# A change to a kernel

A Trainium2 kernel in Tile. Each change is traced through the code before it is run; then its result is given, and at the end why.

## The inputs

From the reference program:

~~~python
D_MODEL = 1024
BATCH = 1
SEQ = 512
DEPTH = 2
CHUNK = 64
N_META = 16
N_HEADS = 8
N_KV_HEADS = 2
HEAD_DIM = 128
KV_GROUP = N_HEADS // N_KV_HEADS
ATTN_WIDTH = N_HEADS * HEAD_DIM
IDX_HEADS = 8
IDX_DIM = 64
TOPK_MAX = 256
Q_BLOCK = 64
ROPE_THETA = 10000.0
RNN_WIDTH = D_MODEL
RNN_BLOCKS = 8
RNN_BLOCK_DIM = RNN_WIDTH // RNN_BLOCKS
RNN_CONV = 4
LRU_C = 8.0
CONV_WIDTH = D_MODEL
CONV_KERNEL = 31
D_FF = -(-8 * D_MODEL // (3 * 256)) * 256
N_BRANCH = 3
NORM_EPS = 1e-6
IN_SPLITS = (
    N_HEADS * HEAD_DIM,
    N_KV_HEADS * HEAD_DIM,
    N_KV_HEADS * HEAD_DIM,
    IDX_HEADS * IDX_DIM,
    IDX_DIM,
    IDX_HEADS,
    RNN_WIDTH,
    RNN_WIDTH,
    2 * CONV_WIDTH,
    N_BRANCH * D_MODEL,
)
IN_WIDTH = sum(IN_SPLITS)
DEPTH_2 = 1
GRID_W = 64
HEAD_DIM_2 = 64
ATTN_W = N_HEADS * HEAD_DIM_2
NA_WIN_H = 8
NA_WIN_W = 16
SSM_W = 512
SSM_GROUP = 16
SSM_GROUPS = SSM_W // SSM_GROUP
SSM_STATE = 64
N_DIR = 2
DT_MIN = 1e-3
DT_MAX = 1e-1
LAMBDA_RE_MAX = -1e-4
def setup_inputs(seed=0):
    out = dict(first_inputs(seed))
    for name, value in second_inputs(seed + 1).items():
        if name != "x":
            out[name + "_2"] = value
    return out
def setup_inputs(seed=0):
    import zlib
    import numpy as np
    out = dict(_drawn_inputs(seed))
    spreads = {}
    factors = {'mix_norm_g': 4.162,
     'q_norm_g': 8.0,
     'k_norm_g': 8.0,
     'rnn_ba': 8.0,
     'rnn_bx': 8.0,
     'conv_dw_b': 4.627,
     'conv_ln_g': 7.586,
     'conv_ln_b': 8.0,
     'ffn_norm_g': 4.947,
     'ffn1_norm_2': 4.015,
     'mix_norm_2': 6.203,
     'na_rpb_2': 64.0,
     'ssm_lam_re_2': 64.0,
     'ssm_lam_im_2': 38.976,
     'ssm_log_dt_2': 41.424,
     'ssm_b_re_2': 55.72,
     'ssm_b_im_2': 55.424,
     'ssm_c_re_2': 55.44,
     'ssm_c_im_2': 55.184,
     'ssm_glu_b_2': 200.0,
     'ffn2_norm_2': 15.692,
     'ple_norm_2': 200.0,
     'ple_w_gate_2': 29.28,
     'p_2': 7.408,
     'ple_w_proj_2': 7.397}
    for name, (base, spread) in spreads.items():
        noise = np.random.default_rng([zlib.crc32(name.encode()), seed]).standard_normal(out[name].shape)
        drawn = base * np.exp(spread * noise) if base else spread * noise
        out[name] = __import__('jax').numpy.asarray(drawn.astype(out[name].dtype))
    for name, factor in factors.items():
        out[name] = (out[name] * factor).astype(out[name].dtype)
    return out
~~~

## The kernel

This version passes the check below. Parts that the changes do not touch are left out, as marked.

~~~python
# ... lines 1 to 6 stand in the diff
from concourse import mybir
from concourse._compat import with_exitstack
import concourse._compat as _compat
def _warn_once_fixed(msg, *args, **kwargs):
    kwargs.pop("level", None)
_compat.warn_once_per_call_stack = _warn_once_fixed
# ... lines 13 to 22 left out
OP = mybir.AluOpType
PSUM = bass.MemoryType.PSUM
DRAM = bass.MemoryType.DRAM
D = 1024
KB = 8
S = 512
NM = 16
T1 = S + NM
# ... lines 31 to 33 left out
HD = 128
NH = 8
QTILES = [(0, 80, 80), (80, 128, 208), (208, 128, 336), (336, 128, 464), (464, 64, 528)]
KBLK = [(0, 128), (128, 128), (256, 128), (384, 128), (512, 16)]
IDX_SCALE = (8 ** -0.5) * (64 ** -0.5)
# ... lines 39 to 44 stand in the diff
    def tables(n, dim):
        inv = np.power(f(10000.0), -np.arange(0, dim, 2, dtype=f) / f(dim)).astype(f)
        ang = (np.arange(n, dtype=f)[:, None] * inv[None, :]).astype(f)
        return np.cos(ang).T.astype(f), np.sin(ang).T.astype(f)
    c, s = tables(T1, 128)
    ca = np.concatenate([c, c], 0)
    sa = np.concatenate([-s, s], 0)
    c, s = tables(T1, 64)
# ... lines 53 to 61 left out
    for ty, (c0, k0) in enumerate(((0, 0), (16, 8), (48, 32))):
# ... lines 63 to 77 left out
def segs(n):
    return [(0, 264), (264, 264)] if n == 528 else [(0, n)]
def v2(ap, n):
    return ap.rearrange("p (a t) -> p a t", a=2) if n == 528 else ap
class Net:
# ... lines 83 to 90 left out
        self.ps = P("ps", 1, space=PSUM)
# ... lines 92 to 94 left out
        self.pm = self.pmx.enter_context(tc.tile_pool(name="m1", bufs=1))
# ... lines 96 to 98 left out
    def tl(self, pool, shape, dt, tag, bufs):
        self.uid += 1
        return pool.tile(shape, dt, tag=tag, name=f"{tag}{self.uid}", bufs=bufs)
    TAGS1 = {"br": (T1, 16), "cv": (T1 + 30, 9), "L": (T1 + 3, 8), "S": (T1, 5), "r": (T1 + 3, 2)}
    TAGS2 = {"br": (S, 16), "X": (S, 16), "S": (S, 7)}
    def big(self, tag, dt=F32):
        if tag == "n":
            return self.tl(self.pn, [128, T1], dt, "n", 16)
        w, b = self.tags[tag]
        return self.tl(self.pm, [128, w], dt, tag, b)
    def mm(self):
        return self.tl(self.ps, [128, 2, 512], F32, "mm", 2)
    def pss(self):
        return self.tl(self.ps, [128, 512], F32, "s", 3)
# ... lines 113 to 123 left out
    def run_low(self, g, d):
        with self.low(d):
            for _ in g:
                pass
# ... lines 128 to 144 left out
        for key, ap, k0, kb, c0, w, perm in chunks:
# ... lines 146 to 148 left out
        self.raw = {}
        self.nload = self.nsplit = self.npc = 0
        self.ready = {}
    def _load(self):
        key, ap, k0, kb, c0, w, perm = self.chunks[self.nload]
        raw = self.tl(self.pw, [128, 8, 128], F32, "raw", RAW)
        src = ap[k0 * 128:(k0 + kb) * 128, c0:c0 + w].rearrange("(k p) c -> p k c", p=128)
        self.nc.sync.dma_start(raw[:, :kb, :w], src)
        self.raw[self.nload] = raw
        self.nload += 1
    def _split(self):
        nc = self.nc
        key, ci, kb, m0, w, perm = self.pieces[self.nsplit]
        while self.nload <= ci:
            self._load()
        raw = self.raw[ci]
        hi = self.tl(self.pw, [128, 8, 128], F32R, "whi", HI)
        lo = self.tl(self.pw, [128, 8, 128], F32R, "wlo", LO)
        if perm:
            for h in range(2):
                src = raw[:, :, m0 + 64 * h:m0 + 64 * h + 64].rearrange("p k (a d) -> p k a d", a=2)
                dst = lambda t: t.rearrange("p k (a h d) -> p k a h d", a=2, h=2)[:, :, :, h]
                nc.scalar.activation(dst(hi), src, AF.Copy)
                nc.vector.tensor_tensor(dst(lo), src, dst(hi).bitcast(F32), op=OP.subtract)
        else:
            src = raw[:, :kb, m0:m0 + w]
            nc.scalar.activation(hi[:, :kb, :w], src, AF.Copy)
            nc.vector.tensor_tensor(lo[:, :kb, :w], src, hi[:, :kb, :w].bitcast(F32), op=OP.subtract)
        self.ready[self.nsplit] = (hi, lo, kb, w)
        self.nsplit += 1
        while self.nload < min(len(self.chunks), ci + RAW):
            self._load()
    def piece(self, key):
        with self.hot(400 if self.npc else 0):
            while self.nsplit < min(self.npc + AHEAD, len(self.pieces)):
                self._split()
        assert self.pieces[self.npc][0] == key, (self.pieces[self.npc][0], key)
        r = self.ready.pop(self.npc)
# ... lines 187 to 205 stand in the diff
    def split(self, src, n, tag, scale=None):
        nc = self.nc
        th, tl = tag if isinstance(tag, tuple) else (tag, tag)
        hi, lo = self.big(th, F32R), self.big(tl, F32R)
        if scale is None:
            nc.scalar.activation(hi[:, :n], src, AF.Copy)
            nc.vector.tensor_tensor(lo[:, :n], src, hi[:, :n].bitcast(F32), op=OP.subtract)
        else:
            if isinstance(scale, float):
                nc.scalar.activation(hi[:, :n], src, AF.Copy, scale=scale)
            else:
                nc.scalar.activation(hi[:, :n], src, AF.Identity, scale=scale)
            nc.vector.scalar_tensor_tensor(lo[:, :n], src, scale, hi[:, :n].bitcast(F32),
                                           op0=OP.mult, op1=OP.subtract)
        return hi, lo
    def rsqrt(self, v, y, t):
        nc = self.nc
# ... lines 223 to 232 stand in the diff
        p = self.pss()
        for i in range(nb):
            w = min(128, n - 128 * i)
            nc.tensor.matmul(p[:w, i:i + 1], acc[:, 128 * i:128 * i + w], self.ones[:, 0:1],
                             start=True, stop=True)
        st = self.tl(self.pc, [128, 3, 8], F32, "tst", 2)
        v, y, t = st[:, 0, :nb], st[:, 1, :nb], st[:, 2, :nb]
        nf = n // 128
        if nf < nb:
            nc.vector.memset(v, 1.0)
            w = n - 128 * nf
            nc.vector.tensor_scalar(v[:w, nf:nb], p[:w, nf:nb], scale, EPS, op0=OP.mult, op1=OP.add)
        nc.vector.tensor_scalar(v[:, :nf], p[:, :nf], scale, EPS, op0=OP.mult, op1=OP.add)
        self.rsqrt(v, y, t)
        return y, st
    def bcast_row(self, y, n, out):
        nc = self.nc
        nb = -(-n // 128)
        for i0 in range(0, nb, 4):
            p = self.pss()
            c0, c1 = 128 * i0, min(n, 128 * (i0 + 4))
# ... lines 254 to 258 left out
    def second_pool(self):
        self.pmx.close()
        self.pmx = ExitStack()
        self.pm = self.pmx.enter_context(self.tc.tile_pool(name="m2", bufs=1, reuse_waits="tile"))
        self.tags = self.TAGS2
    def norm_new(self, n, gcol, tags, otag="n"):
        nm = type("Nm", (), {})()
        nm.n, nm.g, nm.tags, nm.otag = n, gcol, tags, otag
        nm.hg, nm.src = [], []
        nm.acc = None
        return nm
    def norm_feed(self, nm, h, hg=None):
# ... lines 271 to 274 left out
        if nm.acc is None:
            nm.acc = self.tl(self.pn, [128, T1], F32, "acc", 1)
            nc.scalar.activation(nm.acc[:, :n], h[:, :n], AF.Square)
        else:
            sq = self.big("S")
            nc.scalar.activation(sq[:, :n], h[:, :n], AF.Square)
            nc.vector.tensor_tensor(nm.acc[:, :n], nm.acc[:, :n], sq[:, :n], op=OP.add)
    def norm_stat(self, nm):
        nm.y, _ = self.token_stat(nm.acc, nm.n, 1.0 / D)
        nm.R = self.tl(self.pn, [128, T1], F32, "R", 1)
        nm.out = []
    def norm_rows(self, nm):
        self.bcast_row(nm.y, nm.n, nm.R)
    def norm_hooks(self, nm):
        return [lambda: self.norm_stat(nm), lambda: self.norm_rows(nm)]
# ... lines 290 to 296 stand in the diff
    def setup(self):
        nc, a, pc = self.nc, self.a, self.pc
        T = lambda shape, dt, name: pc.tile(shape, dt, tag=name, name=name, bufs=1)
        self.ident = T([128, 128], F32, "ident")
        nc.sync.dma_start(self.ident, a["c_ident"])
# ... lines 302 to 304 left out
        nc.vector.memset(self.omean, 1.0 / D)
    def load_x(self, nm):
        nc, a = self.nc, self.a
        xt = []
        for hf in range(2):
            for i in range(4):
                t = self.big("cv" if hf == 0 else "L")
# ... lines 312 to 314 left out
            if hf == 0:
                ms = [self.big("cv") for _ in range(2)]
# ... lines 317 to 322 stand in the diff
                                self.ident[:16, :16])
        for k in range(KB):
            p = self.pss()
            for i in range(4):
                nc.tensor.transpose(p[:, 128 * i:128 * i + 128], xt[4 * (k // 4) + i][:, 128 * (k % 4):128 * (k % 4) + 128],
# ... lines 328 to 334 stand in the diff
        nc = self.nc
        eng = eng or nc.gpsimd
        out = {}
        total = sum(ap.shape[0] * (ap.shape[1] // 128) for _, ap in rows)
        dst = self.pc.tile([128, total], F32, tag=name, name=name, bufs=1)
        flat = []
        c = 0
        for key, ap in rows:
            kb = ap.shape[1] // 128
            n = ap.shape[0] * kb
            out[key] = dst[:, c:c + n]
            flat.append((ap.rearrange("r (k p) -> (r k) p", p=128), n, c))
            c += n
        i0 = 0
        while i0 < total:
            w = min(128, total - i0)
            st = self.tl(self.pn, [128, 128], F32, "pstage", 1)
            for ap, n, c in flat:
                lo, hi = max(c, i0), min(c + n, i0 + w)
# ... lines 354 to 399 left out
    def rnn_rate(self, pr, pool):
        nc = self.nc
        lam = pr["rnn_lambda"]
        s = self.tl(pool, [128, 6, 8], F32, "rate", 1)
        y, e, z, z2, q, d = (s[:, i] for i in range(6))
        nc.vector.tensor_scalar(y, lam, -1.0, None, op0=OP.mult)
        nc.vector.tensor_tensor(d, lam, y, op=OP.min)
        self.exp_small(d, e, pool, 8)
        nc.vector.tensor_scalar(d, e, 2.0, None, op0=OP.add)
        nc.vector.reciprocal(d, d)
        nc.vector.tensor_tensor(z, e, d, op=OP.mult)
        nc.vector.tensor_tensor(z2, z, z, op=OP.mult)
        nc.vector.tensor_scalar(q, z2, 1.0 / 17, 1.0 / 15, op0=OP.mult, op1=OP.add)
        for i in (13, 11, 9, 7, 5, 3, 1):
            nc.vector.tensor_tensor(q, q, z2, op=OP.mult)
            nc.vector.tensor_scalar(q, q, 1.0 / i, None, op0=OP.add)
        nc.vector.tensor_tensor(q, q, z, op=OP.mult)
        nc.vector.tensor_scalar(y, y, 0.0, None, op0=OP.max)
        cq = self.pc.tile([128, 2, 8], F32, tag="cq", name=f"cq{self.l}", bufs=1)
        nc.vector.scalar_tensor_tensor(cq[:, 0], q, 2.0, y, op0=OP.mult, op1=OP.add)
        nc.vector.tensor_scalar(cq[:, 1], cq[:, 0], -4.0, None, op0=OP.mult)
        nc.vector.tensor_scalar(cq[:, 0], cq[:, 0], 2.0, None, op0=OP.mult)
        return cq
    def mix_chunks(self, l):
        w = self.a["w_in"][l]
        ch = []
        A = lambda key, c0, wd=256, perm=False: ch.append((key, w, 0, 8, c0, wd, perm))
        A("qi", 1536, 256, True)
        A("qi", 1792, 256, True)
        A("ki", 2048, 72)
        def cv(c):
            A("cvg", 4168 + 1024 + 256 * c)
            A("cva", 4168 + 256 * c)
        def branch(b, name, w):
            for c in range(0, 1024, 128 * w):
# ... lines 435 to 442 stand in the diff
        for c in range(4):
            if c == 0:
                cv(3)
            else:
                A("gt", 6216 + 256 * (c - 1))
                if c == 3:
                    A("gt", 6216 + 256 * 3)
            if c < 3:
                A("q", 256 * c + 256)
# ... lines 452 to 454 left out
        for k in (0, 0, 0, 0, 1, 1, 1, 0, 1, 0, 0, 0, 1, 1, 1, 1):
            j = done[k]
# ... lines 457 to 463 stand in the diff
    def mix(self, l):
        nc, a, pc = self.nc, self.a, self.pc
        self.l = l
        pr = self.pr
        n = T1
        off = 0 if l == 0 else NM
        no = n - off
        pm = self.pm
        L = lambda: self.big("L")
        SS = lambda: self.big("S")
        nm = self.nm
        half = self.cs["half"]
        tab = self.tl(pm, [128, 2, T1], F32, "tab", 1)
        nc.sync.dma_start(tab, a["c_rope"][:, 0:2])
        cvs = [self.big("cv") for _ in range(9)]
        ti = cvs[5:7]
        for j in range(2):
            nc.sync.dma_start(ti[j][:, :n], a["c_rope"][:, 2 + j])
# ... lines 482 to 494 stand in the diff
            nc.scalar.activation(q[64:128], p[0:64], AF.Copy)
# ... lines 496 to 508 stand in the diff
        kd, ks = SS(), SS()
        for q in range(4):
            nc.scalar.activation(kd[32 * q:32 * q + 32, :n], kw[32 * (q // 2):32 * (q // 2) + 32, :n], AF.Copy)
            nc.scalar.activation(ks[32 * q:32 * q + 32, :n], kw[32 * (1 - q // 2):32 * (1 - q // 2) + 32, :n], AF.Copy)
        nc.vector.tensor_tensor(kd[:, :n], kd[:, :n], ti[0][:, :n], op=OP.mult)
        nc.vector.tensor_tensor(ks[:, :n], ks[:, :n], ti[1][:, :n], op=OP.mult)
        nc.vector.tensor_tensor(kd[:, :n], kd[:, :n], ks[:, :n], op=OP.add)
# ... lines 516 to 521 stand in the diff
            q0, nq, _ = qt[i]
# ... lines 523 to 534 stand in the diff
        nc.vector.tensor_scalar(pr["conv_dw_w"], pr["conv_dw_w"], 0.5, None, op0=OP.mult)
        gs = pc.tile([128, 1], F32, tag="gs", name=f"gs{l}", bufs=1)
        nc.scalar.activation(gs[0:64], pr["q_norm_g"][64:128, :], AF.Copy)
        nc.scalar.activation(gs[64:128], pr["q_norm_g"][0:64, :], AF.Copy)
        masks = []
        m0 = self.tl(pm, [128, 80], BF, "mk0", 1)
# ... lines 541 to 546 left out
        def score(i):
            q0, nq, ln = qt[i]
            work = self.tl(pm, [128, ln], F32, f"work{i}", 1)
            works.append(work)
# ... lines 551 to 568 stand in the diff
            for pair in ((1, 2), (3, 4)):
                for i in pair:
                    nq, ln = qt[i][1:]
                    if nq == 128:
                        nc.vector.memset(works[i - 1][:64, ln - 64:ln], -1e38)
                for r in range(16):
                    ms = {}
                    for i in pair:
                        nq, work = qt[i][1], works[i - 1]
                        ms[i] = self.tl(pm, [128, 8], F32, "m8", 4)
                        nc.vector.max(out=ms[i][:nq], in_=work[:nq])
                    for i in pair:
                        nq, work = qt[i][1], works[i - 1]
                        nc.vector.match_replace(out=work[:nq], in_to_replace=ms[i][:nq], in_values=work[:nq],
                                                imm_value=-3e38)
                for i in pair:
                    nq, work = qt[i][1], works[i - 1]
# ... lines 586 to 592 stand in the diff
            y = cvs[j - 1]
            ys.append(y)
            f = nc.vector.tensor_scalar(y[:, :no], u[:, off + 30:off + 30 + no], w[:, 30 * 8 + j:30 * 8 + j + 1],
                                    pr["conv_dw_b"][:, j:j + 1], op0=OP.mult, op1=OP.add)
            if last[0] is not None:
                self.after(f, last[0])
            for t in range(30):
                last[0] = nc.vector.scalar_tensor_tensor(y[:, :no], u[:, off + t:off + t + no],
                                                         w[:, t * 8 + j:t * 8 + j + 1], y[:, :no], op0=OP.mult, op1=OP.add)
                yield 0.69
# ... lines 603 to 611 stand in the diff
                o = self.block("cva", xs, n)
                u = cvs[2 * c + e]
# ... lines 614 to 626 stand in the diff
            raw, sq, sw = L(), L(), L()
# ... lines 628 to 640 stand in the diff
                nc.scalar.activation(sw[0:64, :n], raw[64:128, :n], AF.Copy)
                nc.scalar.activation(sw[64:128, :n], raw[0:64, :n], AF.Copy)
                y, _ = self.token_stat(sq, n, 1.0 / HD)
                nc.vector.tensor_tensor(raw[:, :n], raw[:, :n], tab[:, 0], op=OP.mult)
                nc.vector.tensor_tensor(sw[:, :n], sw[:, :n], tab[:, 1], op=OP.mult)
                nc.vector.tensor_tensor(raw[:, :n], raw[:, :n], sw[:, :n], op=OP.add)
                kr[g] = (raw, y)
            yield
            for g in range(2):
                raw, y = kr[g]
                rk = L()
                self.bcast_row(y, n, rk)
                k = self.tl(pm, [128, T1], F32, "kk", 2)
# ... lines 654 to 658 left out
            for g in range(2):
                raw = vr[g]
# ... lines 661 to 667 left out
                nc.scalar.activation(vt[:16, 4, 128 * g:128 * g + 128], p[:16, :128], AF.Copy)
                yield
        fk = finish_keys()
        for c in (1, 2):
            for _ in conv_in(c):
                next(fk, None)
        merged = []
        def gates(c):
            for e in range(2):
                o = self.block("gt", xs, no, off)
                mg = self.tl(self.pn, [128, T1], F32, "h", 8)
                nc.scalar.activation(v2(mg[:, :no], no), self.pv(o, no), AF.Tanh, scale=0.5)
                merged.append(mg)
# ... lines 681 to 696 stand in the diff
        heads = {}
        def queries(c):
            qs, sqs = [], []
            for e in range(2):
                o = self.block("q", xs, no, off)
                sq = L()
                nc.scalar.activation(v2(sq[:, :no], no), self.pv(o, no), AF.Square)
                sw = L()
                q = L()
                rope(o, tab[:, 0], tab[:, 1], q, no, off, sw)
                qs.append(q)
                sqs.append(sq)
                if e == 0:
                    yield
            ps = self.pss()
# ... lines 712 to 726 left out
        def scores(it):
# ... lines 728 to 730 left out
            q0, nq, ln = qt[i]
# ... lines 732 to 734 left out
            if ln <= 512:
                pt = self.pss()
                nc.tensor.matmul(pt[:nq, :ln], qx, kk[g][:, :ln], start=True, stop=True)
                nc.vector.tensor_tensor_reduce(out=sc[:nq, :ln], in0=pt[:nq, :ln], in1=masks[i][:nq, :ln],
                                               scale=1.0, scalar=-3e38, op0=OP.add, op1=OP.max,
# ... lines 740 to 755 left out
        def turn(it):
            q0, nq, ln = qt[it["i"]]
            nb = -(-ln // 128)
            pp = self.pss()
            pT = self.big("r")
            sc = it["sc"]
            for b in range(nb):
                w = min(128, ln - 128 * b)
                nc.tensor.transpose(pp[:w, nq * b:nq * b + nq], sc[:nq, 128 * b:128 * b + w],
                                    self.ident[:nq, :nq])
            nf = ln // 128
            if nf:
                nc.scalar.activation(pT[:, :nq * nf], pp[:, :nq * nf], AF.Copy)
            if nf < nb:
                w = ln - 128 * nf
                nc.scalar.activation(pT[:w, nq * nf:nq * nf + nq], pp[:w, nq * nf:nq * nf + nq], AF.Copy)
            it["pT"] = pT
# ... lines 773 to 808 left out
        for _ in queries(0):
# ... lines 810 to 826 left out
        br = []
# ... lines 828 to 844 left out
        def rnn_gates(j):
            u, wab = uu[j]
            th = []
            for g in range(2):
                t = SS()
                for s0, sn in segs(n):
                    p = self.pss()
                    nc.tensor.matmul(p[:, :sn], wab[:, g], u[:, s0:s0 + sn], start=True, stop=True)
                    nc.scalar.activation(t[:, s0:s0 + sn], p[:, :sn], AF.Tanh, bias=hb[:, g, j:j + 1],
                                         scale=0.5)
                th.append(t)
            t2, q, er, v = L(), th[0], th[1], u
            nc.scalar.activation(t2[:, :n], th[0][:, :n], AF.Tanh, bias=cq[:, 0, j:j + 1], scale=cq[:, 0, j:j + 1])
            ex = nc.scalar.activation(q[:, :n], th[0][:, :n], AF.Exp, bias=cq[:, 1, j:j + 1],
                                      scale=cq[:, 1, j:j + 1])
            nc.vector.scalar_tensor_tensor(v[:, :n], th[1][:, :n], 1.0, u[:, :n], op0=OP.add, op1=OP.mult)
            nc.vector.tensor_scalar(q[:, :n], q[:, :n], 0.5, 0.5, op0=OP.mult, op1=OP.add)
            nc.vector.scalar_tensor_tensor(er[:, :n], t2[:, :n], 1.0, q[:, :n], op0=OP.add, op1=OP.mult)
# ... lines 863 to 870 stand in the diff
            ge = nc.scalar.activation(v2(g[:, :no], no), self.pv(o, no), AF.Gelu_apprx_tanh)
            return g, ge
        def gated(g, h):
            h = h[:, off:n]
            nc.vector.tensor_tensor(h, h, g[:, :no], op=OP.mult)
            hi, lo = self.big("br", F32R), self.big("br", F32R)
            cp = nc.scalar.activation(hi[:, :no], h, AF.Copy)
            nc.vector.tensor_tensor(lo[:, :no], h, hi.bitcast(F32)[:, :no], op=OP.subtract)
            br.append((hi, lo))
            return cp
        for c in range(2):
            st, gl = [], []
            if c == 0:
                rnn_in(0)
                rnn_in(1)
# ... lines 886 to 895 stand in the diff
            for g in gl:
                self.after(g[1], prev)
                prev = g[1]
            for t2, v, q in st:
# ... lines 900 to 905 stand in the diff
            for e in range(2, 4):
                gl.append(gate_in())
# ... lines 908 to 913 left out
        def conv_norm():
            acc = self.tl(self.pn, [128, T1], F32, "acc", 1)
            nc.vector.tensor_tensor(acc[:, :no], ys[0][:, :no], ys[1][:, :no], op=OP.add)
            for j in range(2, 8):
                nc.vector.tensor_tensor(acc[:, :no], acc[:, :no], ys[j][:, :no], op=OP.add)
# ... lines 919 to 924 left out
            acc = self.tl(self.pn, [128, T1], F32, "acc", 1)
            for j in range(8):
# ... lines 927 to 929 left out
                else:
                    sq = self.big("r")
                    nc.scalar.activation(sq[:, :no], ys[j][:, :no], AF.Square)
                    nc.vector.tensor_tensor(acc[:, :no], acc[:, :no], sq[:, :no], op=OP.add)
            yield
            y, _ = self.token_stat(acc, no, 1.0 / D)
            Rc = L()
            self.bcast_row(y, no, Rc)
            yield
            for j in range(8):
                t, th = ys[j], self.big("r")
                nc.vector.tensor_tensor(t[:, :no], t[:, :no], Rc[:, :no], op=OP.mult)
                nc.scalar.activation(t[:, :no], t[:, :no], AF.Identity, bias=pr["conv_ln_b"][:, j:j + 1],
                                     scale=pr["conv_ln_g"][:, j:j + 1])
# ... lines 944 to 959 stand in the diff
        return mb, hd, off, no
    def wout(self, mb, hd, off, no, nm):
        nc = self.nc
        for k in range(KB):
            hr = self.big("S")
            nc.gpsimd.dma_start(hr[:, :no], hd[k][:, off:off + no])
            o = self.block("wout", mb, no)
            h = self.tl(self.pn, [128, T1], F32, "h", 8)
            nc.vector.tensor_tensor(v2(h[:, :no], no), self.pv(o, no), v2(hr[:, :no], no), op=OP.add)
# ... lines 969 to 995 left out
    def ffn(self, nm, n, res, done, atag, bg=None):
# ... lines 997 to 999 left out
        def up(c, xs, raw):
            sl = []
            if raw:
                first = [self.block("g", xs, n, hook=f) for f in self.norm_hooks(nm)]
                R = nm.R
# ... lines 1005 to 1039 left out
        for _ in range(KB):
# ... lines 1041 to 1115 left out
        nm = self.norm_new(n, self.p2["ffn2_norm_2"], ["X"] * 8, "br")
# ... lines 1117 to 1135 left out
        A = lambda key, c0: ch.append((key, w, 0, 8, c0, 256, False))
# ... lines 1137 to 1159 left out
    def cmul(self, ore, oim, ar, ai, br, bi, t, neg=False):
# ... lines 1161 to 1163 left out
        tt(ore, ar, br, op=OP.mult)
        tt(ore, ore, t, op=OP.subtract)
        tt(t, ai, br, op=OP.mult)
# ... lines 1167 to 1172 left out
        nc, a, pm = self.nc, self.a, self.pm
# ... lines 1174 to 1178 left out
        (lre, lim, ldt, dt, A, th, em, r, s, c, sn, cs, x, y, den, cr, ci, r8, er, ei) = (sp[:, i] for i in range(20))
# ... lines 1180 to 1191 left out
        tt(A, lre, dt, op=OP.mult)
        tt(th, lim, dt, op=OP.mult)
        yield 4.0
        nc.scalar.activation(s, A, AF.Tanh, scale=0.5)
# ... lines 1196 to 1208 left out
        ts(th, th, 0.5, None, op0=OP.mult)
        ts(x, th, -1.0, None, op0=OP.mult)
        tt(x, th, x, op=OP.max)
# ... lines 1212 to 1214 left out
        tt(sn, s, c, op=OP.mult)
        ts(sn, sn, 2.0, None, op0=OP.mult)
# ... lines 1217 to 1222 left out
        tt(y, r, sn, op=OP.mult)
        tt(den, lre, lre, op=OP.mult)
        tt(A, lim, lim, op=OP.mult)
        tt(den, den, A, op=OP.add)
        nc.vector.reciprocal(den, den)
        tt(cr, x, lre, op=OP.mult)
        tt(A, y, lim, op=OP.mult)
        tt(cr, cr, A, op=OP.add)
        tt(cr, cr, den, op=OP.mult)
        tt(ci, y, lre, op=OP.mult)
        tt(A, x, lim, op=OP.mult)
        tt(ci, ci, A, op=OP.subtract)
# ... lines 1235 to 1256 left out
        src, dst = (cs, sn), (er, ei)
# ... lines 1258 to 1372 left out
        nc, pm = self.nc, self.pm
        tt = nc.vector.tensor_tensor
        SS = lambda: self.big("S")
        sw = []
# ... lines 1377 to 1466 left out
        nc, a, pm = self.nc, self.a, self.pm
        n = S
        SS = lambda: self.big("S")
# ... lines 1470 to 1472 left out
        first = [self.block("s", nm.hg, n, hook=f) for f in self.norm_hooks(nm)]
        R = nm.R
# ... lines 1475 to 1482 left out
        xs = nm.out
# ... lines 1484 to 1490 left out
        q, k, vt = [], [], []
# ... lines 1492 to 1508 left out
        merged, gate = [], []
# ... lines 1510 to 1568 left out
        def turn(it):
            pp = self.pss()
            for j in range(2):
                nc.tensor.transpose(pp[:, 128 * j:128 * j + 128], it["sc"][:, 128 * j:128 * j + 128], self.ident)
            pT = slot[3 + it["x"] % 2]
            nc.scalar.activation(pT, pp[:, :256], AF.Copy)
            it["pT"] = pT
# ... lines 1576 to 1594 left out
        for _ in project(0):
# ... lines 1596 to 1619 left out
        for _ in gs:
# ... lines 1621 to 1652 left out
        for key, ap, kb in (("pp", a["ple_w_proj_2"][0], 2), ("pg", a["ple_w_gate_2"][0], 8)):
# ... lines 1654 to 1656 left out
    def ple_in(self):
        nc, a, pm = self.nc, self.a, self.pm
# ... lines 1659 to 1663 left out
        for k in range(2):
# ... lines 1665 to 1667 left out
            hi, lo = pt[:, k, 0], pt[:, k, 1]
# ... lines 1669 to 1672 left out
    def ple(self, nm, out):
        nc, a, pm = self.nc, self.a, self.pm
        n = S
        SS = lambda: self.big("S")
        pj = []
# ... lines 1678 to 1686 left out
        R = nm.R
        h = nm.src
        acc = self.tl(self.pn, [128, T1], F32, "acc", 1)
        fin = [self.tl(pm, [128, 2, D], F32, "sw", 2) for _ in range(2)]
        def gate(k):
            o = self.block("pg", nm.hg if k < 3 else nm.out, n)
            t = SS()[:, :n]
            if k < 3:
                nc.vector.tensor_tensor(t, self.pv(o, n), R[:, :n], op=OP.mult)
                nc.scalar.activation(t, t, AF.Tanh, scale=0.5)
# ... lines 1697 to 1741 stand in the diff
        'ffn1_w_gate_2', 'ffn1_w_up_2', 'ffn1_w_down_2', 'mix_norm_2', 'w_in_2', 'na_rpb_2', 'ssm_lam_re_2',
        'ssm_lam_im_2', 'ssm_log_dt_2', 'ssm_b_re_2', 'ssm_b_im_2', 'ssm_c_re_2', 'ssm_c_im_2', 'ssm_d_2',
        'ssm_glu_w_2', 'ssm_glu_b_2', 'w_attn_out_2', 'w_ssm_out_2', 'w_out_2', 'ffn2_norm_2', 'ffn2_w_gate_2',
        'ffn2_w_up_2', 'ffn2_w_down_2', 'ple_norm_2', 'ple_w_gate_2', 'ple_w_proj_2', 'final_norm_2']
# ... lines 1746 to 1750 left out
def kernel(**inputs):
    import concourse.bacc as _bacc
    from concourse.bass_utils import run_bass_kernel_spmd as _run
# ... lines 1754 to 1767 left out
~~~

## The check

Each version is built for the chip and then run in the instruction-level simulator with its race detector on. The run must end, and the outputs must be finite and agree with the reference within bounds. A version can fail by a data race, a semaphore race, a deadlock, NaN or inf, wrong values, a read of memory that it has not written, or a refusal by the build. The simulator fills memory that was never written with NaN and refuses most reads of bytes that still belong to an earlier tile. Tile gives a tile its slot at its first write; tiles of one tag take their slots in the order in which the code first writes them, while other ready work may be reordered; a deadlock over slots is found when the kernel is built.

## Change 1, to the kernel above

~~~diff
--- before.py
+++ after.py
@@ -1,6 +1,7 @@
 import math
 from collections import deque
 from contextlib import ExitStack
+from itertools import chain
 import numpy as np
 import concourse.bass as bass
 import concourse.tile as tile
@@ -39,6 +40,8 @@
 NEG = -1e30
 CONVLOW = 4000
 HOOK = 4
+DEFER = 2
+TAIL = 2
 RAW, HI, LO, AHEAD = 2, 4, 4, 2
 def const_arrays():
     f = np.float32
@@ -187,19 +190,27 @@
         self.npc += 1
         return r
     def block(self, key, xs, n, off=0, out=None, first=True, last=True, hook=None):
-        nc = self.nc
         hi, lo, kb, w = self.piece(key)
         o = out if out is not None else self.mm()
-        for k in range(kb):
+        self.product(o, hi, lo, kb, w, xs, segs(n), off, first, last, hook)
+        return o
+    def product(self, o, hi, lo, kb, w, xs, sg, off=0, first=True, last=True, hook=None, ks=None):
+        for k in ks or range(kb):
             xh, xl = xs[k]
             if hook is not None and k == HOOK:
                 hook()
             for j, (wt, x) in enumerate(((lo, xh), (hi, xl), (hi, xh))):
-                for b, (s0, sn) in enumerate(segs(n)):
-                    nc.tensor.matmul(o[:w, b, :sn], wt[:, k, :w], x[:, off + s0:off + s0 + sn],
-                                     start=first and k == 0 and j == 0,
-                                     stop=last and k == kb - 1 and j == 2)
-        return o
+                for b, (s0, sn) in enumerate(sg):
+                    self.nc.tensor.matmul(o[:w, b, :sn], wt[:, k, :w], x[:, off + s0:off + s0 + sn],
+                                          start=first and k == 0 and j == 0,
+                                          stop=last and k == kb - 1 and j == 2)
+    def block_pair(self, key, xs, n):
+        ps = [self.piece(key) for _ in range(2)]
+        os = [self.mm() for _ in range(2)]
+        for k in range(KB):
+            for (hi, lo, kb, w), o in zip(ps, os):
+                self.product(o, hi, lo, kb, w, xs, segs(n), ks=[k])
+        return os
     @staticmethod
     def pv(o, n, r0=0, r1=128):
         return o[r0:r1, :, :264] if n == 528 else o[r0:r1, 0, :n]
@@ -223,10 +234,9 @@
         nc.vector.tensor_scalar(y.bitcast(I32), v.bitcast(I32), -0.5, float(0x5f3759df),
                                 op0=OP.mult, op1=OP.add)
         for _ in range(3):
-            nc.vector.tensor_tensor(t, y, y, op=OP.mult)
+            nc.vector.scalar_tensor_tensor(t, y, -0.5, y, op0=OP.mult, op1=OP.mult)
             nc.vector.tensor_tensor(t, t, v, op=OP.mult)
-            nc.vector.tensor_scalar(t, t, -0.5, 1.5, op0=OP.mult, op1=OP.add)
-            nc.vector.tensor_tensor(y, y, t, op=OP.mult)
+            nc.vector.scalar_tensor_tensor(y, t, 1.5, y, op0=OP.add, op1=OP.mult)
     def token_stat(self, acc, n, scale):
         nc = self.nc
         nb = -(-n // 128)
@@ -290,7 +300,7 @@
     def norm_apply(self, nm):
         nc, n = self.nc, nm.n
         k = len(nm.out)
-        t = self.big("S")
+        t = self.big("r" if "r" in self.tags else "S")
         nc.vector.scalar_tensor_tensor(t[:, :n], nm.src[k][:, :n], nm.g[:, k:k + 1], nm.R[:, :n],
                                        op0=OP.mult, op1=OP.mult)
         nm.out.append(self.split(t[:, :n], n, nm.otag))
@@ -317,6 +327,8 @@
                 for j in range(2):
                     nc.scalar.dma_start(ms[j][:16, :512], a["meta"][:, 512 * j:512 * j + 512])
         self.h = []
+        self._split()
+        self._split()
         pm = self.pss()
         for k in range(KB):
             nc.tensor.transpose(pm[:, 16 * k:16 * k + 16], ms[k // 4][:16, 128 * (k % 4):128 * (k % 4) + 128],
@@ -328,7 +340,10 @@
                                     self.ident)
             h = self.tl(self.pn, [128, T1], F32, "h", 8)
             nc.vector.tensor_copy(h[:, :16], pm[:, 16 * k:16 * k + 16])
-            nc.scalar.activation(h[:, 16:T1], p, AF.Copy)
+            if k % 2:
+                nc.vector.tensor_copy(h[:, 16:T1], p)
+            else:
+                nc.scalar.activation(h[:, 16:T1], p, AF.Copy)
             self.h.append(h)
             self.norm_feed(nm, h)
     def params(self, rows, name, eng=None):
@@ -435,8 +450,8 @@
                 A("gt", 6216 + 1024 * b + c, 128 * w)
                 ch.append(("o", self.a[name][l], 0, 8, c, 128 * w, False))
         cv(0)
+        A("v", 1280)
         A("k", 1024)
-        A("v", 1280)
         cv(1)
         cv(2)
         A("q", 0)
@@ -457,7 +472,7 @@
             A("yg" if k else "xr", (3144 if k else 2120) + 128 * j, 128)
             done[k] += 1
         branch(1, "w_o_rnn", 2)
-        branch(2, "w_o_conv", 4)
+        branch(2, "w_o_conv", 8)
         for c in range(4):
             ch.append(("wout", self.a["w_out"][l], 0, 8, 256 * c, 256, False))
         return ch
@@ -482,13 +497,19 @@
         hd = self.tl(self.pd, [KB, 128, T1], F32, "hsp", 1)
         for k in range(KB):
             nc.gpsimd.dma_start(hd[k], nm.src[k][:, :n])
-        first = [self.block("qi", nm.hg, no, off, hook=f) for f in self.norm_hooks(nm)]
+        first = []
+        if l == 0:
+            for o in self.block_pair("qi", nm.hg, n):
+                t = L()
+                nc.scalar.activation(v2(t[:, :n], n), self.pv(o, n), AF.Copy)
+                first.append(v2(t[:, :n], n))
+        first += [self.pv(self.block("qi", nm.hg, no, off, hook=f), no) for f in self.norm_hooks(nm)]
         R = nm.R
         rt = cvs[7:9]
         for j in range(2):
             nc.vector.tensor_tensor(rt[j][:, :n], ti[j][:, :n], R[:, :n], op=OP.mult)
-        def rope(o, C, Sg, dst, m=n, s0=0, sw=None):
-            p = self.pv(o, m)
+        def rope(o, C, Sg, dst, m=n, s0=0, sw=None, flat=False):
+            p = o if flat else self.pv(o, m)
             sw = SS() if sw is None else sw
             q = v2(sw[:, :m], m)
             nc.scalar.activation(q[0:64], p[64:128], AF.Copy)
@@ -496,13 +517,14 @@
             nc.vector.tensor_tensor(v2(dst[:, :m], m), p, v2(C[:, s0:s0 + m], m), op=OP.mult)
             nc.vector.tensor_tensor(sw[:, :m], sw[:, :m], Sg[:, s0:s0 + m], op=OP.mult)
             nc.vector.tensor_tensor(dst[:, :m], dst[:, :m], sw[:, :m], op=OP.add)
-        qi = []
-        for b in range(4):
-            o = first[b] if b < 2 else self.block("qi", nm.hg, no, off)
-            t = L()
-            rope(o, rt[0], rt[1], t, no, off)
-            qi.append(t)
-            self.norm_apply(nm)
+        qi = {}
+        def turn_q(b):
+            if b >= len(first):
+                first.append(self.pv(self.block("qi", nm.hg, no, off), no))
+            qi[b] = L()
+            rope(first[b], rt[0], rt[1], qi[b], no, off, flat=True)
+        for b in ((2, 3) if l == 0 else (0, 1, 2, 3)):
+            turn_q(b)
         o = self.block("ki", nm.hg, n)
         kw = SS()
         nc.vector.tensor_tensor(v2(kw[:72, :n], n), self.pv(o, n, 0, 72), v2(R[:72, :n], n), op=OP.mult)
@@ -516,6 +538,9 @@
         ki = [L(), L()]
         for j in range(2):
             nc.vector.tensor_scalar(ki[j][:, :n], kd[:, :n], half[:, j:j + 1], None, op0=OP.mult)
+        if l == 0:
+            turn_q(0)
+            turn_q(1)
         qt = QTILES if l == 0 else [(16, 64, 80)] + QTILES[1:]
         wi = self.tl(pm, [128, 5, 8], F32, "wi", 1)
         for i in range(1, 5):
@@ -523,12 +548,9 @@
             p = self.pss()
             nc.tensor.transpose(p[:nq, :72], kw[:72, q0:q0 + nq], self.ident[:72, :72])
             nc.scalar.activation(wi[:nq, i], p[:nq, 64:72], AF.Copy, scale=IDX_SCALE)
-        self.norm_apply(nm)
-        self.norm_apply(nm)
         while len(nm.out) < KB:
             self.norm_apply(nm)
         xs = nm.out
-        cq = self.rnn_rate(pr, pm)
         hb = pc.tile([128, 2, 8], F32, tag="hb", name=f"hb{l}", bufs=1)
         nc.vector.tensor_scalar(hb[:, 0], pr["rnn_ba"], 0.5, None, op0=OP.mult)
         nc.vector.tensor_scalar(hb[:, 1], pr["rnn_bx"], 0.5, None, op0=OP.mult)
@@ -551,18 +573,16 @@
             step = 512 if ln <= 512 else 264
             for h in range(8):
                 wcol = wi[:nq, i, h:h + 1]
-                r = self.big("r") if h else None
+                r = self.big("r")
                 for s0 in range(0, ln, step):
                     w = min(step, ln - s0)
                     p = self.pss()
                     nc.tensor.matmul(p[:nq, :w], qi[h // 2][:, q0 - off:q0 - off + nq], ki[h % 2][:, s0:s0 + w],
                                      start=True, stop=True)
-                    if h == 0:
-                        nc.vector.tensor_scalar(work[:nq, s0:s0 + w], p[:nq, :w], 0.0, wcol,
-                                                op0=OP.max, op1=OP.mult)
-                    else:
-                        nc.scalar.activation(r[:nq, s0:s0 + w], p[:nq, :w], AF.Relu)
-                if h:
+                    nc.scalar.activation(r[:nq, s0:s0 + w], p[:nq, :w], AF.Relu)
+                if h == 0:
+                    nc.scalar.activation(work[:nq], r[:nq, :ln], AF.Copy, scale=wcol)
+                else:
                     nc.vector.scalar_tensor_tensor(work[:nq], r[:nq, :ln], wcol, work[:nq],
                                                    op0=OP.mult, op1=OP.add)
         def topk():
@@ -586,7 +606,7 @@
                     nc.vector.tensor_scalar(work[:nq], work[:nq], -2e38, NEG, op0=OP.is_ge, op1=OP.mult)
                     masks.append(work)
                 yield
-        ys = []
+        ys, later = [], []
         last = [None]
         def conv(j, u):
             w = pr["conv_dw_w"]
@@ -603,9 +623,13 @@
         def conv_in(c):
             th = []
             for e in range(2):
-                o = self.block("cvg", xs, n)
+                o = self.block("cvg", xs if c else nm.hg, n)
                 t = SS()
-                nc.scalar.activation(v2(t[:, :n], n), self.pv(o, n), AF.Tanh, scale=0.5)
+                if c:
+                    nc.scalar.activation(v2(t[:, :n], n), self.pv(o, n), AF.Tanh, scale=0.5)
+                else:
+                    nc.vector.tensor_tensor(v2(t[:, :n], n), self.pv(o, n), v2(R[:, :n], n), op=OP.mult)
+                    nc.scalar.activation(t[:, :n], t[:, :n], AF.Tanh, scale=0.5)
                 th.append(t)
                 yield
             for e in range(2):
@@ -614,13 +638,28 @@
                 nc.vector.memset(u[:, :30], 0.0)
                 nc.vector.scalar_tensor_tensor(v2(u[:, 30:30 + n], n), v2(th[e][:, :n], n), 1.0,
                                                self.pv(o, n), op0=OP.add, op1=OP.mult)
-                self.run_low(conv(2 * c + e, u), CONVLOW)
+                if 2 * c + e < KB - DEFER:
+                    self.run_low(conv(2 * c + e, u), CONVLOW)
+                else:
+                    later.append(conv(2 * c + e, u))
                 yield
-        cin = conv_in(0)
+        vt = self.tl(pm, [128, 5, 256], F32, "vt", 1)
+        vr = []
+        def values_in():
+            for g in range(2):
+                o = self.block("v", xs, n)
+                raw = SS()
+                nc.scalar.activation(v2(raw[:, :n], n), self.pv(o, n), AF.Copy)
+                vr.append(raw)
+                yield
+        cin = chain(conv_in(0), values_in())
+        next(cin)
+        next(cin)
         for i in range(1, 5):
             score(i)
-            next(cin)
+            next(cin, None)
         self.run_low(topk(), 700)
+        cq = self.rnn_rate(pr, pm)
         kk, kr = [], []
         for g in range(2):
             o = self.block("k", xs, n)
@@ -628,13 +667,6 @@
             nc.scalar.activation(v2(raw[:, :n], n), self.pv(o, n), AF.Identity, scale=pr["k_norm_g"])
             nc.scalar.activation(v2(sq[:, :n], n), self.pv(o, n), AF.Square)
             kr.append((raw, sq, sw))
-        vt = self.tl(pm, [128, 5, 256], F32, "vt", 1)
-        vr = []
-        for g in range(2):
-            o = self.block("v", xs, n)
-            raw = SS()
-            nc.scalar.activation(v2(raw[:, :n], n), self.pv(o, n), AF.Copy)
-            vr.append(raw)
         def finish_keys():
             for g in range(2):
                 raw, sq, sw = kr[g]
@@ -681,16 +713,16 @@
                 yield
         def branch(xb, w, between):
             for c in range(8 // w):
-                between(c)
                 th = []
                 for e in range(w):
+                    between(w * c + e)
                     o = self.block("gt", xs, no, off)
-                    t = SS()
+                    t = L() if e < w - 4 else SS()
                     nc.scalar.activation(v2(t[:, :no], no), self.pv(o, no), AF.Tanh, scale=0.5)
                     th.append(t)
                 for e in range(w):
                     m = merged[w * c + e]
-                    o = self.block("o", xb, no)
+                    o = self.block("o", xb(), no)
                     tv = v2(th[e][:, :no], no)
                     nc.vector.scalar_tensor_tensor(tv, tv, 1.0, self.pv(o, no), op0=OP.add, op1=OP.mult)
                     nc.vector.tensor_tensor(m[:, :no], m[:, :no], th[e][:, :no], op=OP.add)
@@ -863,8 +895,8 @@
             nc.vector.tensor_scalar(er[:, :n], er[:, :n], -1.0, 2.0, op0=OP.mult, op1=OP.add)
             nc.vector.tensor_tensor(q[:, :n], q[:, :n], er[:, :n], op=OP.mult)
             nc.vector.tensor_tensor(v[:, :n], v[:, :n], q[:, :n], op=OP.mult)
-            nc.vector.tensor_scalar(q[:, :n], q[:, :n], 2.0, -1.0, op0=OP.mult, op1=OP.add)
-            return (t2, v, q), ex
+            vm = nc.vector.tensor_scalar(q[:, :n], q[:, :n], 2.0, -1.0, op0=OP.mult, op1=OP.add)
+            return (t2, v, q), (ex, vm)
         def gate_in():
             o = self.block("yg", xs, no, off)
             g = self.big("br")
@@ -886,10 +918,10 @@
             for e in range(3):
                 if e < 2:
                     rnn_in(4 * c + e + 2)
-                s3, ex = rnn_gates(4 * c + e)
+                s3, (ex, vm) = rnn_gates(4 * c + e)
                 st.append(s3)
             gl.append(gate_in())
-            s3, ex = rnn_gates(4 * c + 3)
+            s3, (ex, vm) = rnn_gates(4 * c + 3)
             st.append(s3)
             gl.append(gate_in())
             prev = ex
@@ -900,6 +932,10 @@
                 sq = nc.scalar.activation(t2[:, :n], t2[:, :n], AF.Sqrt)
                 self.after(sq, prev)
                 prev = sq
+            if c:
+                last[0] = vm
+                for g in later:
+                    self.run_low(g, CONVLOW)
             for t2, v, q in st:
                 nc.vector.tensor_tensor(v[:, :n], v[:, :n], t2[:, :n], op=OP.mult)
                 nc.vector.tensor_tensor_scan(t2[:, :n], q[:, :n], v[:, :n], 0.0, op0=OP.mult, op1=OP.add)
@@ -944,16 +980,19 @@
                 nc.scalar.activation(th[:, :no], t[:, :no], AF.Tanh, scale=0.5)
                 nc.vector.scalar_tensor_tensor(t[:, :no], th[:, :no], 1.0, t[:, :no], op0=OP.add, op1=OP.mult)
         cn = conv_norm()
-        def between(c):
-            pg = next(self.pgen, None)
-            self.pnext = pg or self.pnext
-            if cn is not None and c:
+        def between(i, steps):
+            if i % 4 == 0:
+                self.pnext = next(self.pgen, None) or self.pnext
+            if i in steps:
                 next(cn)
-        branch(br, 2, between)
-        self.run_low(cn, 30)
-        cb = [self.split(t[:, :no], no, "br", scale=0.5) for t in ys]
-        cn = None
-        branch(cb, 4, between)
+        cb = []
+        def conv_out():
+            if not cb:
+                self.run_low(cn, 30)
+                cb.extend(self.split(t[:, :no], no, "br", scale=0.5) for t in ys)
+            return cb
+        branch(lambda: br, 2, lambda i: between(i, (6,)))
+        branch(conv_out, 8, lambda i: between(i, (0, 3)))
         for self.pnext in self.pgen:
             pass
         mb = [self.split(m[:, :no], no, "br", scale=0.5) for m in merged]
@@ -1697,45 +1736,62 @@
             else:
                 nc.scalar.activation(t, self.pv(o, n), AF.Tanh, scale=0.5)
             return t
-        def add(k, t):
-            hk = h[k][:, :n]
-            nc.vector.scalar_tensor_tensor(t, t, 1.0, pj[k][:, :n], op0=OP.add, op1=OP.mult)
+        def add(k, t, c0=0, w=S):
+            hk = h[k][:, c0:c0 + w]
+            av = acc[:, c0:c0 + w]
+            nc.vector.scalar_tensor_tensor(t, t, 1.0, pj[k][:, c0:c0 + w], op0=OP.add, op1=OP.mult)
             nc.vector.tensor_tensor(hk, hk, t, op=OP.add)
-            self.fin_block(k, hk, acc, fin)
-        th = []
-        for k in range(3):
-            th.append(gate(k))
-            for _ in range(3 if k < 2 else 2):
-                self.norm_apply(nm)
+            if k == 0:
+                nc.scalar.activation(av, hk, AF.Square)
+            else:
+                sq = SS()[:, :w]
+                nc.scalar.activation(sq, hk, AF.Square)
+                nc.vector.tensor_tensor(av, av, sq, op=OP.add)
+            g = SS()[:, :w]
+            nc.vector.tensor_scalar(g, hk, self.p2["final_norm_2"][:, k:k + 1], None, op0=OP.mult)
+            late.append((k, g, c0, w))
+        late = []
+        def turn():
+            k, g, c0, w = late.pop(0)
+            p = self.pss()
+            for i in range(w // 128):
+                nc.tensor.transpose(p[:, 128 * i:128 * i + 128], g[:, 128 * i:128 * i + 128], self.ident)
+            for q in range(w // 256):
+                nc.scalar.activation(fin[c0 // 256 + q][:, :, 128 * k:128 * k + 128],
+                                     p[:, 256 * q:256 * q + 256].rearrange("p (i d) -> p i d", i=2), AF.Copy)
+        for _ in range(KB):
+            self.norm_apply(nm)
+        th = [gate(k) for k in range(3)]
         for k in range(3):
             add(k, th[k])
-        for k in range(3, KB):
-            add(k, gate(k))
-        y, _ = self.token_stat(acc, n, 1.0 / D)
-        for i in range(4):
-            f = fin[i // 2][:, i % 2]
-            if i % 2:
-                nc.scalar.activation(f, f, AF.Copy, scale=y[:, i:i + 1])
-            else:
-                nc.vector.tensor_scalar(f, f, y[:, i:i + 1], None, op0=OP.mult)
-            nc.sync.dma_start(out[0, 128 * i:128 * i + 128, :], f)
-    def fin_block(self, k, hk, acc, fin):
-        nc = self.nc
-        n = S
-        if k == 0:
-            nc.scalar.activation(acc[:, :n], hk, AF.Square)
-        else:
-            sq = self.big("S")
-            nc.scalar.activation(sq[:, :n], hk, AF.Square)
-            nc.vector.tensor_tensor(acc[:, :n], acc[:, :n], sq[:, :n], op=OP.add)
-        g = self.big("S")
-        nc.vector.tensor_scalar(g[:, :n], hk, self.p2["final_norm_2"][:, k:k + 1], None, op0=OP.mult)
-        p = self.pss()
-        for i in range(4):
-            nc.tensor.transpose(p[:, 128 * i:128 * i + 128], g[:, 128 * i:128 * i + 128], self.ident)
+        for k in range(3, KB - TAIL):
+            t = gate(k)
+            for _ in range(3 if k == 3 else 1):
+                turn()
+            add(k, t)
+        ws = [self.piece("pg") for _ in range(TAIL)]
         for q in range(2):
-            nc.scalar.activation(fin[q][:, :, 128 * k:128 * k + 128],
-                                 p[:, 256 * q:256 * q + 256].rearrange("p (i d) -> p i d", i=2), AF.Copy)
+            c0 = 256 * q
+            for k in range(KB - TAIL, KB):
+                hi, lo, kb, w = ws[k - KB + TAIL]
+                o = self.mm()
+                self.product(o, hi, lo, kb, w, nm.out, [(0, 256)], c0)
+                t = SS()[:, :256]
+                nc.scalar.activation(t, o[:, 0, :256], AF.Tanh, scale=0.5)
+                if late:
+                    turn()
+                add(k, t, c0, 256)
+            if q:
+                turn()
+            y, _ = self.token_stat(acc[:, c0:c0 + 256], 256, 1.0 / D)
+            for i in range(2):
+                f = fin[q][:, i]
+                if i:
+                    nc.scalar.activation(f, f, AF.Copy, scale=y[:, i:i + 1])
+                else:
+                    nc.vector.tensor_scalar(f, f, y[:, i:i + 1], None, op0=OP.mult)
+                r = 256 * q + 128 * i
+                nc.sync.dma_start(out[0, r:r + 128, :], f)
 _INS = ['x', 'meta', 'mix_norm_g', 'w_in', 'q_norm_g', 'k_norm_g', 'rnn_conv_w', 'rnn_conv_b', 'rnn_wa', 'rnn_ba',
         'rnn_wx', 'rnn_bx', 'rnn_lambda', 'conv_dw_w', 'conv_dw_b', 'conv_ln_g', 'conv_ln_b', 'w_o_attn', 'w_o_rnn',
         'w_o_conv', 'w_out', 'ffn_norm_g', 'w_ffn_gate', 'w_ffn_up', 'w_ffn_down', 'p_2', 'ffn1_norm_2',
~~~

### Trace

1. Hunks in diff order.
 - Imports and constants: `chain`, `DEFER`, `TAIL`.
 - `block` split into `product` and `block_pair`: tag "mm", 2 slots, weight tags "whi"/"wlo".
 - `rsqrt`: Newton step in three instructions instead of four.
 - `norm_apply`: scratch tag "r" where it exists.
 - `load_x`: two early `_split()` calls, and half of the `h` copies on VectorE.
 - `mix_chunks`: "v" before "k", and the w_o_conv branch at width 8.
 - `mix` head: `first`, `rope(flat=True)`, `turn_q`, tag "L" (8 slots).
 - `norm_apply` calls regrouped; `rnn_rate` moved later.
 - `score`: h = 0 goes through "r" and ScalarE.
 - `conv_in`: c = 0 gate on `nm.hg`; convs 6 and 7 put in `later`.
 - `values_in`: chained after `conv_in(0)`, tag "S" (5 slots).
 - `branch`, `between`, `conv_out`: new calling form, tags "L" and "S".
 - `rnn_gates`: also returns `vm`; deferred convs run at c = 1.
 - `ple`: `late`, `turn`, and a tail in two token halves; tiles `fin` (tag "sw"), `acc`, "S", "s" PSUM.

2. `product`: is `ks or range(kb)` safe for `ks=[0]`? The list is non-empty, so it is truthy and k = 0 runs. In `block_pair` each output has start at k = 0, j = 0 and stop at k = 7, j = 2. The two "mm" tiles hold separate bank pairs, so interleaving by k never has two groups open in one bank. The PSUM page's rule that a second `first_mm` clears the bits of its bank is not touched. With AHEAD = 2, the second `piece` raises `nsplit` to at most 3, inside 4 weight slots.

3. `rsqrt`: t = (y·-0.5)·y, then t·v, then (t+1.5)·y. This equals y(1.5 - 0.5·v·y²). Closed.

4. `mix` head, l = 0. "L" tiles in order: two `first` copies, qi[2], qi[3], ki twice, qi[0], qi[1]: eight, the slot count. The two copies end after `turn_q(0)` and `turn_q(1)`, so later `L()` calls find slots. The pieces of "qi" go to b = 0, 1 (pair) and then 2, 3 (the two hook blocks), matching the heads. The copies are unnormalised, and `rt` already carries R. `first[b]` is `v2(t)`, [128, 2, 264], the same form as `pv`. With the first operand now in SBUF, `rope`'s multiply has two SBUF inputs, both from partition 0, so the quadrant hang condition of the Trainium skill's VectorE page does not arise. For l = 1, `first` starts with two hook blocks, and `turn_q(2)` and `turn_q(3)` append two more.

5. `score`, h = 0: is a per-partition scale legal with `AF.Copy`? The removed line `nc.scalar.activation(f, f, AF.Copy, scale=y[:, i:i + 1])` of the checked version has that form, and the ScalarE page gives pointer scales. `r` is 531 wide, ln at most 528, and every column of `r[:nq, :ln]` is written by the Relu segments before it is read. relu(p)·wcol is the old value.

6. Chunk order against consumption: cvg, cvg, cva, cva, v, v, k, k. `next(cin)` twice takes both cvg. The four score trips take cva, cva, v, v, since `chain` moves on to `values_in` at the fifth call. The two "k" blocks follow. The assertion in `piece` holds. For cvg at c = 0, `hg` times R replaces `xs`, then tanh with 0.5. The two `vr` tiles and two `th` tiles come to four of five "S" slots.

7. Deferred convs: `later` gets j = 6, 7. Their bodies run at c = 1, after `last[0] = vm`, an earlier VectorE instruction, so no cycle appears. `ys` then holds eight entries before `conv_norm` starts at `between` index 6 of the next branch. `y = cvs[j - 1]` overwrites `cvs[5]`, read by conv 5; Tile orders that by the tile.

8. `branch` at width 8: 4 "L" and 4 "S" tiles are held while `conv_out` runs. `conv_norm` asks for `Rc` in "L" (five of eight) and "r". Lines 919 to 924 are left out. `next(cn)` is called three times, at 6, 0 and 3, as many as before at c = 1, 2, 3, so it is not exhausted sooner. `conv_out` drains it before the first "o" product. The chunk list has "gt" of 1024 columns and then "o" of 1024, as consumed.

9. Early `_split()` in `load_x` needs `self.pieces` set. The driver is left out, so this stays open.

10. `ple`, "S" slots: three `th`, then g0, sq1, g1, sq2, g2. The eighth needs `th[0]`, which is free after `add(0)`. No lock follows.

11. `ple`, the contents of `late`:
 - After `add(0..2)`: [g0, g1, g2].
 - k = 3: `turn()` three times leaves []; `add` gives [g3].
 - k = 4: one turn, then [g4].
 - k = 5: one turn, then [g5].
 - So `fin[0]` and `fin[1]` then have columns 0 to 639 written (k = 0 to 4).

12. Tail, q = 0, c0 = 0:
 - k = 6: `if late: turn()` pops g5 and writes columns 640:768 of both `fin` tiles. `add(6, t, 0, 256)` leaves [g6].
 - k = 7: the turn pops g6 and writes `fin[0][:, :, 768:896]`. `add(7, t, 0, 256)` leaves [g7].
 - Then `if q:` / `turn()` is tested with q = 0 and does not run.

 Are columns 896:1024 of `fin[0]` written by anything else before the scaling? The only printed writer is `fin[c0 // 256 + q][:, :, 128 * k:128 * k + 128]` inside `turn`, and g7 is still in the list.

13. The next lines for q = 0 are `f = fin[q][:, i]` and then, for i = 0, `nc.vector.tensor_scalar(f, f, y[:, i:i + 1], ...)`. `f` is [128, 1024] including columns 896:1024. That reads 128 fp32 columns on every partition that this tile has never written. i = 1 does the same on ScalarE, and the DMA sends both rows to `out`.

14. Can Tile move the missing writer ahead? The g7 of q = 0 is turned only at q = 1, k = 6, later in the code, and writes the same bytes that the scaling reads and writes. Tile tracks that as a write after a read, so it keeps the scaling first. Every schedule meets the read before the write.

15. For q = 1: k = 6 pops the old g7, k = 7 pops g6, and `if q: turn()` pops g7. `fin[1]` is therefore complete before its scaling, and only the first half is broken.

16. What the stale bytes are: `fin` takes slots of tag "sw", so columns 896:1024 hold either an earlier tile's bytes or memory never written. The simulator refuses the first and fills the second with NaN. Either way the scaling reads memory that its tile has not written.

17. Ranking: the read in step 13 is certain on every schedule. The left-out lines of steps 8 and 9 give no shown fault. The forecast is a refused read of unwritten or foreign bytes of `fin[0]` in the first token half, with NaN in the output the less likely label.

Verdict before the run: it reads memory that it has not written, or goes out of bounds (chance of passing: 3 in 100).

### Result

The version read memory that it had not written, or went out of bounds.

~~~text
RuntimeError: Attempt to read data for sbuf tensor sw4826_31136 (id: 3740) accessed memory that's potentially conflicting with
  - sw4369_28571 (line 104, id: 3357)
~~~

## Trying a fix

Steps 12 to 14 found it: `sw4826_31136` is evidently the `fin` tile read by the scaling, and `sw4369_28571` the earlier tile whose bytes remain in its unwritten columns. Each half needs its last `turn()` before scaling, so the guard `if q:` is the line to remove.

~~~diff
--- before.py
+++ after.py
@@ -1782,6 +1782,5 @@
                     turn()
                 add(k, t, c0, 256)
-            if q:
-                turn()
+            turn()
             y, _ = self.token_stat(acc[:, c0:c0 + 256], 256, 1.0 / D)
             for i in range(2):
~~~

At q = 0 the turns pop g5, g6 and g7, so columns 0 to 1023 of `fin[0]` are written before its scaling. At q = 1 the list starts empty, `if late:` skips one turn, and g6 and g7 follow, so no pop meets an empty list. No tile is added, and g7 leaves its "S" slot sooner. The remaining risk is wrong values elsewhere in this large change, which the stopped run never compared. Chance of passing: 88 in 100.

The patched version passed the check.

The run confirms that an unconditional `turn()` before each half's scaling removes the refused read and that the values agree with the reference; the patched version was not run on a chip. It cures the fault with the same five turns in the tail. In the order of the code, g7 of q = 0 is now transposed before the first q = 1 product, no longer behind it. No other printed place needs mending.

## Why change 1 failed

The rule, from the check's description, is that memory that has not been written may not be read, and that most reads of bytes that still belong to an earlier tile are refused, the scaling's among them. It applies to the whole operand, so all 1024 columns of `f` need a writer before the scaling. Before the change `fin_block` protected these lines: it transposed each block at once, and the scaling stood after the loop over all eight. A chip would be harmed too (not run): by the code, old bytes would be scaled and sent to `out` rows 0 to 255, columns 896 to 1023.

The trace in hindsight. Steps 12 and 13 decided it: the queue of g5, g6, g7 and the untaken `if q:`. Recounted, eight "L" tiles, four of five "S" slots, three `next(cn)` calls and columns 896:1024 agree with the code. Step 16 left two possibilities; the message settles it as bytes of an earlier "sw" tile. Step 9's doubt about `self.pieces`, and the slot counts of steps 8 and 10, which rested partly on left-out lines, are settled as far as the build: the program was built and ran up to this read. The values of the earlier hunks are settled by the run of the patched version, as a whole and not hunk by hunk. No second fault showed.

To carry over. When a change defers writes through a queue and drains it in a loop that also consumes the destination, list the queue at each consumption point, first trip included, and check that every column read has already been popped.
